# A change to a kernel

A Trainium2 kernel in raw Bass. Each change is traced through the code before it is run; then its result is given, and at the end why.

## The inputs

From the reference program:

~~~python
D_MODEL = 2048
BATCH = 1
SEQ = 256
DEPTH = 1
GRID_W = 64
CTX_LEN = 256
HA = 8
DK_A = 128
DV_A = 128
WK_A = HA * DK_A
WA = HA * DV_A
CHUNK_A = 64
POOL_WINDOWS = (2, 4, 8, 16)
N_POOL = 4
POOL_GW = 256
WB = N_POOL * POOL_GW
HQ = 8
HKV = 2
GQ = HQ // HKV
HD = 128
WC = HQ * HD
WINDOW = 128
BLOCK_Q = 128
ROPE_THETA = 10000.0
N_BRANCH = 3
BRANCH_W = 1024
D_FF = 4 * D_MODEL
N_ADA = 6
LN_EPS = 1e-5
RMS_EPS = 1e-6
ALPHA = (2.0 * DEPTH) ** 0.25
BETA = (8.0 * DEPTH) ** -0.25
COL_AQ = 0
COL_AI = COL_AQ + WK_A
COL_AG = COL_AI + WA
COL_AFF = COL_AG + WA
COL_AFB = COL_AFF + WK_A
COL_B = COL_AFB + WK_A
COL_CQ = COL_B + WB
COL_CK = COL_CQ + WC
COL_CV = COL_CK + HKV * HD
COL_GATE = COL_CV + HKV * HD
N_COLS = COL_GATE + N_BRANCH * D_MODEL
kernel_name = 'hybrid_dit_hgrn2_pool_swa_trunk'
_drawn_inputs = setup_inputs
def setup_inputs(seed: int = 0) -> dict:
    key = jax.random.key(seed)
    ks = jax.random.split(key, 20)
    def nrm(k, shape, s):
        return jax.random.normal(k, shape, jnp.float32) * s
    return {
        'x': nrm(ks[0], (BATCH, SEQ, D_MODEL), 1.0),
        'c': nrm(ks[1], (BATCH, D_MODEL), 1.0),
        'ctx': nrm(ks[2], (BATCH, CTX_LEN, D_MODEL), 1.0),
        'c_ctx': nrm(ks[3], (D_MODEL,), 1.0),
        'w_ada': nrm(ks[4], (DEPTH, D_MODEL, N_ADA * D_MODEL), 0.3 * D_MODEL ** -0.5),
        'b_ada': nrm(ks[5], (DEPTH, N_ADA * D_MODEL), 0.02),
        'w_in': nrm(ks[6], (DEPTH, D_MODEL, N_COLS), D_MODEL ** -0.5),
        'hgrn_lb': nrm(ks[7], (DEPTH, 2, WK_A), 0.1),
        'hgrn_norm': 1.0 + nrm(ks[8], (DEPTH, WA), 0.1),
        'pool_w': nrm(ks[9], (DEPTH, N_POOL, POOL_GW, POOL_GW), POOL_GW ** -0.5),
        'pool_scale': 1.0 + nrm(ks[10], (DEPTH, WB), 0.1),
        'attn_sink': nrm(ks[11], (DEPTH, HQ), 0.5),
        'w_branch': nrm(ks[12], (DEPTH, N_BRANCH, BRANCH_W, D_MODEL), BRANCH_W ** -0.5),
        'w_out': nrm(ks[13], (DEPTH, D_MODEL, D_MODEL), BETA * D_MODEL ** -0.5),
        'ln1_g': 1.0 + nrm(ks[14], (DEPTH, D_MODEL), 0.1),
        'ln1_b': nrm(ks[15], (DEPTH, D_MODEL), 0.02),
        'w_ff1': nrm(ks[16], (DEPTH, D_MODEL, D_FF), D_MODEL ** -0.5),
        'w_ff2': nrm(ks[17], (DEPTH, D_FF, D_MODEL), BETA * D_FF ** -0.5),
        'ln2_g': 1.0 + nrm(ks[18], (DEPTH, D_MODEL), 0.1),
        'ln2_b': nrm(ks[19], (DEPTH, D_MODEL), 0.02),
    }
def setup_inputs(seed=0):
    import zlib
    import numpy as np
    out = dict(_drawn_inputs(seed))
    spreads = {}
    factors = {'ctx': 8.0,
     'c_ctx': 8.0,
     'b_ada': 3.76,
     'hgrn_norm': 23.758,
     'pool_scale': 8.0,
     'attn_sink': 8.0,
     'ln1_b': 2.745,
     'ln2_b': 2.931}
    for name, (base, spread) in spreads.items():
        noise = np.random.default_rng([zlib.crc32(name.encode()), seed]).standard_normal(out[name].shape)
        drawn = base * np.exp(spread * noise) if base else spread * noise
        out[name] = jnp.asarray(drawn.astype(out[name].dtype))
    for name, factor in factors.items():
        out[name] = (out[name] * factor).astype(out[name].dtype)
    return out
~~~

## The kernel

This version passes the check below. Parts that the changes do not touch are left out, as marked.

~~~python
from contextlib import ExitStack
import numpy as np
import concourse.bass as bass
from concourse import mybir
F32 = mybir.dt.float32
F32R = mybir.dt.float32r
U8 = mybir.dt.uint8
ALU = mybir.AluOpType
ACT = mybir.ActivationFunctionType
AX = mybir.AxisListType.X
P = 128
D = 2048
T = 256
C = 256
KT = D // P
PW = 512
CK = 4
HEADS = 8
HD = 128
# ... lines 20 to 39 left out
class Stream:
# ... lines 41 to 43 left out
        self.split_order, self.halves = [], {}
        self.ring = RAW + EXTRA
        self.slots, self.uses, self.holder = [], [], []
    def add(self, kind, name, n, src, index, halves=2):
        self.place[name, n] = at = len(self.order)
        slot = at % self.ring
        before = [m for m in range(at) if self.slots[m] == slot]
        self.slots.append(slot)
        self.uses.append(len(before) + 1)
        self.holder.append(before[-1] if before else None)
        self.nth[name, n] = self.count[kind]
        self.count[kind] += 1
        self.order.append((kind, name, n, src, index))
        if kind == "s":
            self.split_order.append((name, n))
            first = sum(count for _, count in self.halves.values())
            self.halves[name, n] = (first, halves)
# ... lines 61 to 68 left out
    def split(self, name, n):
        return sum(self.halves[name, n])
# ... lines 71 to 85 left out
    for kt in range(KT):
# ... lines 87 to 90 left out
        if kt in (1, 5, 9, 14):
# ... lines 92 to 130 left out
ST = stream()
class Panels:
# ... lines 133 to 136 left out
        self.last, self.base, self.before, self.own = {}, {}, {}, {}
    def together(self, banks, order, who):
        for at, (name, n, h) in enumerate(order):
# ... lines 140 to 146 left out
        for name, own in banks.items():
# ... lines 148 to 152 left out
    def add(self, name, first, chunks, banks, who):
        for n in range(first, first + chunks):
            for h in range(2):
                if n == first + chunks - 1 and h == 1:
                    self.base[name, first] = self.blocks
                    self.blocks += len(banks)
                    self.last[ST.half(name, n, h)] = ("blk_done", self.blocks)
                else:
                    self.used += 1
                    self.last[ST.half(name, n, h)] = ("w_used", self.used)
        self.before[name, first] = [self.bank.get(b) for b in banks]
        self.own[name, first] = self.emptied[who]
        for b in banks:
            self.emptied[who] += 1
            self.bank[b] = (who, self.emptied[who])
SIDE = ("side 0", "side 1", "side 2", "side 3")
def panels():
    pn = Panels()
    four = (0, 1, 2, 3)
# ... lines 172 to 175 left out
        if step >= KEY_LAG and (step - KEY_LAG) % 4 == 3:
            order.append(("keys", (step - KEY_LAG) // 4, 0))
    pn.together({"vals": four, "keys": ("side 2", "side 3")}, order, "A")
    pn.add("vals", 4, 4, four, "A")
# ... lines 180 to 190 stand in the diff
            pn.add("gates", 24 * j + 6 * pp + 4, 2, (2, 3), "V")
    for i in range(4):
        pn.add("out", 4 * i, 4, (0, 1) if i % 2 == 0 else (2, 3), "V")
    for f in range(4):
        for i in range(4):
            pn.add("mlp", 32 * f + 4 * i, 4, (four, SIDE)[i % 2], "V")
        for i in range(4):
            pn.add("mlp", 32 * f + 16 + 4 * i, 4, (0, 1) if i % 2 == 0 else (2, 3), "V")
    return pn
PN = panels()
def build(nc, vecs, cst, rcnt, masks, xT, xtok, rows, w_ad1, w_ada, w_in, w_ck, w_cv, pool_w, w_br, w_out, w_f1, w_f2, outT):
    weights_of = {"w_ad1": w_ad1, "w_ada": w_ada, "w_in": w_in, "w_ck": w_ck, "w_cv": w_cv, "w_br": w_br, "w_out": w_out,
                  "w_f1": w_f1, "w_f2": w_f2}
    with ExitStack() as ctx:
        KB = 1024
# ... lines 206 to 208 left out
        def at(name, shape, off, dt=F32):
            return nc.alloc_sbuf_tensor_at(name, shape, dt, offset=base + int(off))
        slots = [at(f"raw{n}", [P, CK, PW], off * KB)
                 for n, off in enumerate((0, 8, 16, 24, 160, 168, 184, 208))]
        whi = at("whi", [P, 4, 2, PW], 32 * KB, F32R)
        wlo = at("wlo", [P, 4, 2, PW], 48 * KB, F32R)
        whi_end = at("whi_end", [P, 4, 2, PW], 128 * KB, F32R)
        wlo_end = at("wlo_end", [P, 4, 2, PW], 144 * KB, F32R)
        HALVES = ST.split(*ST.split_order[-1])
# ... lines 218 to 242 left out
        q_t = ctx_half("q_t", 0, HEADS)
        ya = ctx_half("ya", 8, HEADS)
        cq = ctx_half("cq", 24, HEADS)
        xb = ctx_half("xb", 16, HEADS)
# ... lines 247 to 284 left out
        ks = at("ks", [P, 2, T], 160 * KB)
        pin = at("pin", [P, 2, 272], 168 * KB)
        win = [at("win0", [P, 2, 272], 168 * KB + 2304), at("win1", [P, 2, 272], 168 * KB + 4608)]
        pd = at("pd", [P, HEADS, T], 176 * KB)
# ... lines 289 to 294 stand in the diff
        asum_hi = at("asum_hi", [P, PW], 216 * KB + 4 * K_COS, F32R)
        onesR = at("onesR", [P, P], 216 * KB + 4480, F32R)
        sg = at("sg", [P, 2, PW], 212 * KB)
        sq = at("sq", [P, 4, T], 212 * KB)
# ... lines 299 to 310 left out
        both = at("both", [P, 2, 2], 216 * KB + 5952)
        col = at("col", [P, 2, 8], 216 * KB + 6080)
        ones = at("ones", [P, P], 222 * KB)
        main = ctx.enter_context(nc.psum_tensor("main", [P, 4, 512], F32))
        side = ctx.enter_context(nc.psum_tensor("side", [P, 4, 512], F32))
        ADA_PS = 448
        def sem(name):
            return ctx.enter_context(nc.semaphore(name))
# ... lines 319 to 321 left out
        ended = {"w_used": sem("w_used"), "blk_done": sem("blk_done")}
        w_used, blk_done = ended["w_used"], ended["blk_done"]
        freed = {"A": sem("freed_by_act"), "V": sem("freed_by_dve")}
        (vec_in, mods_in, cst_in, mask_in, pool_ld, ax_ld, g1_ld, ln_ld, g2_ld, stored, silu_sig, silu_in, silu_hi, am_out, am_used,
# ... lines 326 to 338 stand in the diff
        def level_blocks(t, h):
            return t.rearrange("p e (n a h) -> p (e n) a h", a=2, h=h)
        def keys_of(unit):
            return slice(384, 512) if unit % 2 == 0 else slice(256, 384)
        def heads_of(it, b):
            first = (it % 2) * PW + HD * b
            return slice(first, first + HD)
        def cols(n):
            return slice(PW * n, PW * (n + 1))
# ... lines 348 to 355 left out
        def _(sp):
            for n, (kind, name, k, src, index) in enumerate(ST.order):
# ... lines 358 to 361 left out
                if ST.holder[n] is not None:
# ... lines 363 to 365 left out
                    elif was == "s":
                        sp.wait_ge(lo_made, ST.split(old, o))
# ... lines 368 to 380 left out
            for q in (1, 3):
                sp.wait_ge(y_out, q + 1)
                sp.dma_start(outT[0, :, cols(q)], res[:, 0, cols(q)]).then_inc(stored, 16)
            for n, q in enumerate((3, 2)):
                sp.wait_ge(row_out, n + 1)
                sp.dma_start(outT[1, :, cols(q)], res[:, 1, cols(q)]).then_inc(stored, 16)
            sp.wait_ge(y_out, 5)
            sp.dma_start(outT[1, :, cols(0)], res[:, 1, cols(0)]).then_inc(stored, 16)
        @block.scalar
        def _(act):
            A = nc.scalar.activation
            drain = nc.scalar.drain
            def split(name, n, halves=None):
                slot = ST.slot(name, n)
                act.wait_ge(raw_full[slot], ST.full(name, n))
                for h in halves or ST.halves_of(name, n):
                    q = ST.half(name, n, h)
                    if half_before(q):
                        which, count = half_before(q)
                        act.wait_ge(ended[which], count)
                    nc.scalar.copy(half_at(q)[0], slots[slot][:, 2 * h:2 * h + 2]).then_inc(hi_made, 1)
# ... lines 402 to 404 left out
            def blk(name, first, b):
                act.wait_ge(blk_done, PN.base[name, first] + b + 1)
# ... lines 407 to 409 left out
            A(sm[:].rearrange("p v k -> p (v k)"), vv[:, V_C:V_C + 2 * KT], ACT.Sigmoid).then_inc(silu_sig, 1)
            act.wait_ge(silu_in, 1)
            act.wait_ge(cleared, 1)
            nc.scalar.copy(sR[:, :, 0:2], sm[:].rearrange("p v k -> p k v")).then_inc(silu_hi, 1)
            def sums_out(n):
# ... lines 415 to 417 left out
                nc.scalar.copy(am[:, n % 2, 0:256], side[:, 1, 256 * (n % 2):256 * (n % 2) + 256]).then_inc(am_out, 1)
# ... lines 419 to 425 left out
            for kt in range(KT):
                sums_out(kt)
                modulated(kt)
                if kt == 0:
                    act.wait_ge(vals_in, 16)
                    nc.scalar.copy(whi[:, 0], slots[ST.slot("vals", 0)][:, 0:2]).then_inc(hi_made, 1)
# ... lines 432 to 440 left out
            def values_out(t):
                for b in range(4):
                    blk("vals", 4 * t, b)
                    nc.scalar.copy((vc, vl)[b // 2][:, b % 2, PW * t:PW * (t + 1)],
                                   main[:, b]).then_inc(freed["A"], 1)
            split("vals", 4)
            values_out(0)
            for b in range(2):
                blk("keys", 0, b)
                nc.scalar.copy(ak[:, b], side[:, 2 + b]).then_inc(freed["A"], 1)
# ... lines 451 to 455 left out
            for b in range(2):
                blk("cv", 0, b)
                nc.scalar.copy(av[:, 2 * b:2 * b + 2].rearrange("p a n -> p (a n)"),
                               main[:, 2 + b]).then_inc(freed["A"], 1)
            def key_copy(it):
                act.wait_ge(key_tr, it + 1)
                nc.scalar.copy(kcT[:], side[:, 0:2].rearrange("p a b -> p (a b)")).then_inc(key_cp, 1)
            def state_copy(it):
                act.wait_ge(st_ps, it + 1)
                nc.scalar.copy(st[:, 4 * it:4 * it + 4].rearrange("p a b -> p (a b)"), side[:, 2]).then_inc(st_cp, 1)
            def gate_log(it, b):
                L = zLs[b % 2]
                drain()
                A(L[:], z4[:, b], ACT.Abs)
                drain()
                A(L[:], L[:], ACT.Exp, scale=-1.0)
                drain()
                A(L[:], L[:], ACT.Ln, bias=1.0).then_inc(z_log, 1)
            def gate_keys(it, b):
                act.wait_ge(z_arg, it * 4 + b + 1)
                A(kctx[:, b], zLs[b % 2][:, 0:C], ACT.Exp).then_inc(key_in, 1)
            act.wait_ge(cleared, 2)
            nc.scalar.preload_act_table_set("natural_log_exp_and_others")
            for it in range(4):
# ... lines 480 to 489 left out
                for b in range(4):
                    if b == 3 and it:
                        gate_keys(it - 1, 3)
                    if b in (0, 3):
# ... lines 494 to 499 stand in the diff
                    key_copy(2)
                if k == 2:
                    state_copy(2)
                if 1 <= k < 5:
                    gate_keys(3, k - 1)
# ... lines 505 to 517 stand in the diff
                A(o_r[i], side[:, 0:2].rearrange("p a (c b) -> p (a c) b", b=T), ACT.Ln, scale=4.0 / HD,
                  bias=4.0 * RMS_EPS)
                drain()
                A(o_r[i], o_r[i], ACT.Exp, scale=-0.5).then_inc(o_rs, 1)
                nc.scalar.preload_act_table_set("exp_and_others")
            def level_scores(i, k):
# ... lines 524 to 526 left out
                for tile in range(2):
                    half = 1 - tile if LEVELS[k] == 128 else tile
                    last = nc.scalar.copy(pT[:, tile, :, half * P:(half + 1) * P],
                                          side[:, 2 * (k % 2) + tile].rearrange("p (e t) -> p e t", e=4))
                last.then_inc(lv_cp, 1)
# ... lines 532 to 537 stand in the diff
                nc.scalar.copy(ks[64:128, 0], ak[0:64, h, C:]).then_inc(at_sw, 1)
            nc.scalar.preload_act_table_set("exp_and_others")
            for i in range(2):
                for k in range(12):
                    split_after("mix", 12 * i + k)
                    if i and k == 0:
# ... lines 544 to 555 stand in the diff
                        act.wait_ge(lv_arg, i * 9 + k + 1)
                        t = lv[k % 2][:].rearrange("p a e t -> p (a e t)")
                        A(t, t, ACT.Exp).then_inc(lv_exp, 1)
                    if k == 9:
                        act.wait_ge(lv_sc, i * 9 + 8)
                        A(lv[1][:, 0], lf[:, 4 * i:4 * i + 4], ACT.Exp)
                        A(lv[1][:, 1], lf[:, 4 * i + 8:4 * i + 12], ACT.Exp).then_inc(o_exp, 1)
# ... lines 563 to 568 stand in the diff
                nc.scalar.copy(yR[j % 2][:, :, 0], (ya, xb, cq)[j]).then_inc(y_hi, 1)
            def sum_high(n):
                act.wait_ge(at_rot, 2)
                act.wait_ge(ada_used, n * 4 + 4)
                if n > 8:
                    act.wait_ge(asum_ps, n)
                nc.scalar.copy(asum_hi[:], asum[:]).then_inc(sum_hi, 1)
            def gate_out(j, pp):
                first = 24 * j + 6 * pp
                for t in range(2):
                    blk("gates", first, t)
                    A(sg[:, t], main[:, t], ACT.Tanh, scale=0.5).then_inc(freed["A"], 1)
            def attended(h, e):
                act.wait_ge(at_o, h * 4 + e + 1)
                nc.scalar.copy(cq[:, h * 4 + e], side[:, 3, 0:T]).then_inc(at_y, 1)
            def attend(h, k):
                u, odd = divmod(k - ATTEND - 2, 2)
                if not odd and 0 <= u < 8:
                    act.wait_ge(at_max, h * 8 + u + 1)
                    c = col[:, u % 2]
                    A(pr[:, u % 2], side[:, u % 2], ACT.Exp, bias=c[:, 2:3], scale=SCALE, accum_out=c[:, 3:4])
                    sink = h * 4 + (V_SINK + u // 2)
                    A(c[:, 4:5], vv[:, sink:sink + 1], ACT.Exp, bias=c[:, 2:3]).then_inc(at_exp, 1)
                u, odd = divmod(k - ATTEND - 4, 2)
                if not odd and 0 <= u < 8:
                    act.wait_ge(at_tr, h * 8 + u + 1)
                    nc.scalar.copy(prT[:, (u // 2) % 2, :, (u % 2) * P:(u % 2 + 1) * P],
# ... lines 596 to 599 left out
            def pools_out():
                for b in range(8):
                    act.wait_ge(pool_ps, b // 2 * 2 + 2 if b < 6 else b + 1)
                    A(xb[:, b], side[:, (b % 7) // 2, (b % 7) % 2 * T:(b % 7) % 2 * T + T], ACT.Identity,
                      scale=vv[:, V_PSC + b:V_PSC + b + 1]).then_inc(pool_y, 1)
# ... lines 605 to 631 left out
            def merged_hi(pp):
                act.wait_ge(m_tr, pp + 1)
                src = side[:, 2 * (pp % 2):2 * (pp % 2) + 2].rearrange("p a (c b) -> p (a c) b", b=T)
                nc.scalar.mul(mR[:, 4 * pp:4 * pp + 4, 0], src, 0.5).then_inc(m_hi, 1)
            for pp in range(4):
                for k in range(6):
# ... lines 638 to 644 left out
                    if pp < 2 and k == 4:
                        act.wait_ge(ax_ld, 16)
                        nc.scalar.mul(ax[:, pp], ax[:, pp], ALPHA).then_inc(ax_in, 1)
            nc.scalar.preload_act_table_set("natural_log_exp_and_others")
            for n in range(15):
                split_after("out", n)
                if n == 0:
                    act.wait_ge(blk_done, PN.base["gates", 70] + 2)
# ... lines 653 to 655 left out
            def inverse_std(n, t):
                act.wait_ge(var_in, 2 * n + t + 1)
                A(rs[:, t:t + 1], mv[:, t, 1:2], ACT.Ln, bias=LN_EPS)
                drain()
                A(rs[:, t:t + 1], rs[:, t:t + 1], ACT.Exp, scale=-0.5).then_inc(rs_out, 1)
            inverse_std(0, 0)
            act.wait_ge(nm_out, 1)
# ... lines 663 to 666 left out
            def h2_high(q, own, nth):
                act.wait_ge(h2_tr, nth + 1)
                if q >= 2:
                    act.wait_ge(h2_lo, 2 * q + 2)
# ... lines 671 to 676 left out
                affine(h2[:, 4 * q + 1, 0], 1).then_inc(h2_hi, 1)
# ... lines 678 to 680 left out
                affine(h4[:, q % 2, 3], 3).then_inc(h2_hi, 1)
            def hidden_in(f, i):
                if f or i:
                    act.wait_ge(hid_lo, 4 * f + i)
                for b in range(4):
                    blk("mlp", 32 * f + 4 * i, b)
                    nc.scalar.copy(sq[:, b], (main, side)[i % 2][:, b, 0:T]).then_inc(hid_in, 1)
            def hidden_high(f, i):
                act.wait_ge(hid_pos, 4 * f + i + 1)
                A(hid[:, 4 * i:4 * i + 4, 0], sq[:], ACT.Square).then_inc(hid_hi, 1)
# ... lines 691 to 702 left out
            for f in range(4):
                for n in range(32):
# ... lines 705 to 712 left out
                    if f == 1 and n == 1:
                        act.wait_ge(x1_done, 1)
# ... lines 715 to 717 left out
            act.wait_ge(y_out, 1)
            act.dma_start(outT[0, :, cols(0)], res[:, 0, cols(0)]).then_inc(stored, 16)
            act.wait_ge(y_out, 3)
            act.dma_start(outT[0, :, cols(2)], res[:, 0, cols(2)]).then_inc(stored, 16)
            inverse_std(1, 1)
            for n, q in enumerate((3, 2, 1)):
                act.wait_ge(scaled, n + 1)
                nc.scalar.copy(res[:, 1, cols(q)], side[:, q]).then_inc(row_out, 1)
            act.wait_ge(row_out, 3)
# ... lines 727 to 729 left out
        def _(pool):
            nc.gpsimd.memset(sR[:].rearrange("p k n -> p (k n)"), 0.0).then_inc(cleared, 1)
            pool.wait_ge(mask_in, 16)
            nc.gpsimd.tensor_copy(mk[:], mk_in[:]).then_inc(cleared, 1)
            TT = nc.gpsimd.tensor_tensor
# ... lines 735 to 741 left out
            def level_args(i, k):
                h = LEVELS[k]
                t = lv[k % 2]
                if h == 0:
                    for n in range(2):
                        own = slice(4 * i + 8 * n, 4 * i + 8 * n + 4)
# ... lines 748 to 790 left out
            def merge(j, pp):
                for t in range(2):
                    drain()
                    pool.wait_ge(freed["V"], PN.own["gates", 24 * j + 6 * pp + 4] + t + 1)
# ... lines 795 to 798 left out
            for n in range(4):
# ... lines 800 to 802 left out
                src, lo, hi = pin, 0, 272
                for step in range(n + 1):
# ... lines 805 to 807 left out
                    lo, hi = lo + left, hi - right
# ... lines 809 to 825 left out
            for n in range(16):
                pool.wait_ge(hid_hi, n + 1)
                TT(sq[:], sq[:], sq[:], ALU.mult)
                drain()
                own = slice(n % 4 * 4, n % 4 * 4 + 4)
                TT(hid[:, own, 1], sq[:], hid[:, own, 0].bitcast(F32), ALU.subtract).then_inc(hid_lo, 1)
        @block.vector
        def _(dve):
            TT, TS, STT = nc.vector.tensor_tensor, nc.vector.tensor_scalar, nc.vector.scalar_tensor_tensor
            drain = nc.vector.drain
            def split(name, n, halves=None):
                slot = ST.slot(name, n)
                for h in halves or ST.halves_of(name, n):
                    q = ST.half(name, n, h)
                    dve.wait_ge(hi_made, q + 1)
                    TT(half_at(q)[1], slots[slot][:, 2 * h:2 * h + 2], half_at(q)[0].bitcast(F32),
                       ALU.subtract).then_inc(lo_made, 1)
# ... lines 843 to 845 left out
            def blk(name, first, b):
                dve.wait_ge(blk_done, PN.base[name, first] + b + 1)
# ... lines 848 to 860 left out
            def sum_low(n):
                dve.wait_ge(sum_hi, n - 7)
                TT(asum_lo[:], asum[:], asum_hi[:].bitcast(F32), ALU.subtract).then_inc(sum_lo, 1)
# ... lines 864 to 909 left out
            def gate_block(it, b, backward):
# ... lines 911 to 915 left out
                STT(zm[:], z, 0.0, L[:], ALU.max, ALU.add)
                STT(z, z, 0.0, L[:], ALU.min, ALU.subtract)
# ... lines 918 to 936 left out
            for it in range(4):
                for k in range(4):
                    split_after("forget", 4 * it + k)
                    for _ in range(1 if it else 2):
                        ada_sum(done)
# ... lines 942 to 954 stand in the diff
                if LEVELS[k]:
                    TT(t[:, 0], t[:, 0], q_t[:, 4 * i:4 * i + 4], ALU.mult).then_inc(lv_op, 1)
                else:
                    TT(t[:, 1], t[:, 0], t[:, 1], ALU.add).then_inc(lv_op, 1)
# ... lines 959 to 969 left out
            def outputs(i):
# ... lines 971 to 973 left out
                for e in range(4):
                    last = STT(ya[:, i * 4 + e], o_r[i][:, e], vv[:, i * 4 + (V_NORM + e):i * 4 + (V_NORM + e + 1)],
                               ya[:, i * 4 + e], ALU.mult, ALU.mult)
                last.then_inc(y_done, 1)
            for i in range(2):
                for k in range(12):
                    if 1 <= k < 10:
                        level_operands(i, k - 1)
                    split_after("mix", 12 * i + k)
                    if i == k == 0:
                        dve.wait_ge(asum_ps, 8)
                        dve.wait_ge(cleared, 2)
# ... lines 986 to 989 left out
                    if k == 10:
                        dve.wait_ge(o_exp, i + 1)
                        q4 = q_t[:, 4 * i:4 * i + 4]
                        TT(lv[1][:, 0], lv[1][:, 0], q4, ALU.mult)
                        TT(lv[1][:, 1], lv[1][:, 1], q4, ALU.mult).then_inc(o_op, 1)
# ... lines 995 to 1009 stand in the diff
            nc.vector.tensor_copy(onesR[:], ones[:])
            STT(shift[:], sc2, 1.0, l1b, ALU.add, ALU.mult)
            drain()
            TT(sh2, sh2, shift[:], ALU.add)
            STT(sc2, sc2, 1.0, l1g, ALU.add, ALU.mult)
            def branch_low(j):
                dve.wait_ge(y_hi, j + 1)
                TT(yR[j % 2][:, :, 1], (ya, xb, cq)[j], yR[j % 2][:, :, 0].bitcast(F32),
                   ALU.subtract).then_inc(y_lo, 1)
            def branch_out(j, pp):
                first = 24 * j + 6 * pp + 4
                for t in range(2):
                    dve.wait_ge(freed["A"], PN.own["gates", first - 4] + t + 1)
                    blk("gates", first, t)
                    if j == 0:
                        STT(m_t[:, t, cols(pp)], sg[:, t], 1.0, main[:, 2 + t], ALU.add,
                            ALU.mult).then_inc(freed["V"], 1)
                    else:
# ... lines 1028 to 1030 left out
                        STT(gz[:, 2 * t:2 * t + 2], as_rows(sg[:, t]), 1.0, as_rows(main[:, 2 + t]),
                            ALU.add, ALU.mult).then_inc(freed["V"], 1)
# ... lines 1033 to 1074 left out
            def merged_lo(pp):
                dve.wait_ge(m_hi, pp + 1)
                src = side[:, 2 * (pp % 2):2 * (pp % 2) + 2].rearrange("p a (c b) -> p (a c) b", b=T)
                STT(mR[:, 4 * pp:4 * pp + 4, 1], src, 0.5, mR[:, 4 * pp:4 * pp + 4, 0].bitcast(F32),
                    ALU.mult, ALU.subtract).then_inc(m_lo, 1)
# ... lines 1080 to 1095 left out
            def out_rows(i, t):
                blk("out", 4 * i, t)
                out = res[:, t, cols(i)]
                TT(out.rearrange("p (a b) -> p a b", b=C), as_rows(main[:, 2 * (i % 2) + t]), in_rows(g1b, i),
                   ALU.mult).then_inc(freed["V"], 1)
# ... lines 1101 to 1104 left out
                if i == 3:
                    drain()
                    nc.vector.bn_aggr(mv[:, t], stat[:, t].rearrange("p a b -> p (a b)")).then_inc(var_in, 1)
            for n in range(15):
                split_after("out", n)
                if n == 0:
                    merged_lo(3)
                    dve.wait_ge(ax_in, 2)
# ... lines 1113 to 1119 left out
            dve.wait_ge(rs_out, 1)
            TS(nm[:, 0:1], mv[:, 0, 0:1], -1.0, rs[:, 0:1], ALU.mult, ALU.mult).then_inc(nm_out, 1)
            def h2_low(q, own, nth):
                src = side[:, 2 * (q % 2):2 * (q % 2) + 2].rearrange("p a (c b) -> p (a c) b", b=T)
                dve.wait_ge(h2_hi, 2 * nth + 1)
# ... lines 1125 to 1130 left out
                for h in range(2):
                    if h:
                        dve.wait_ge(h2_hi, 2 * nth + 2)
                    two = slice(4 * q + 2 * h, 4 * q + 2 * h + 2)
                    TT(h2[:, two, 1, own], h4[:, q % 2, 2 * h:2 * h + 2, own], h2[:, two, 0, own].bitcast(F32),
                       ALU.subtract).then_inc(h2_lo, 1)
            def hidden_out(f, i):
                for b in range(4):
                    dve.wait_ge(hid_in, 16 * f + 4 * i + b + 1)
                    TT(sq[:, b], sq[:, b], (main, side)[i % 2][:, b, T:2 * T], ALU.add).then_inc(freed["V"], 1)
                drain()
                nc.vector.tensor_scalar_max(sq[:], sq[:], 0.0).then_inc(hid_pos, 1)
            def ff_out(f, i, t):
                blk("mlp", 32 * f + 16 + 4 * i, t)
                src, out = main[:, 2 * (i % 2) + t], acc[:, t, cols(i)]
                if f == 0:
                    nc.vector.tensor_copy(out, src).then_inc(freed["V"], 1)
                elif f < 3:
                    TT(out, out, src, ALU.add).then_inc(freed["V"], 1)
                else:
                    out = res[:, t, cols(i)]
                    TT(out, src, g2b[:, cols(i)], ALU.mult).then_inc(freed["V"], 1)
            def ff_rows(i, t):
# ... lines 1154 to 1158 left out
                if i == 3:
                    drain()
                    nc.vector.bn_aggr(mv[:, t], stat[:, t].rearrange("p a b -> p (a b)")).then_inc(var_in, 1)
            def last_rows(t):
                dve.wait_ge(rs_out, 3)
                for q in range(4):
# ... lines 1165 to 1168 left out
                    STT(out, out, rs[:, t:t + 1], lnb[:, cols(q)], ALU.mult, ALU.add).then_inc(y_out, 1)
            def residual_rows(t, i):
# ... lines 1171 to 1177 left out
                if t == 1 and i == 3:
                    last.then_inc(x1_done, 1)
# ... lines 1180 to 1189 left out
            dve.wait_ge(rs_out, 2)
# ... lines 1191 to 1234 left out
            def centre(q):
                out = res[:, 1, cols(q)]
                return STT(out, out, mv[:, 1, 0:1], lng[:, cols(q)], ALU.subtract, ALU.mult)
            centre(3).then_inc(centred, 1)
            dve.wait_ge(rs_out, 4)
            TS(diag[:], cs[:, K_ID:K_ID + P], rs[:, 1:2], None, ALU.mult).then_inc(diag_made, 1)
            centre(2).then_inc(centred, 1)
            centre(1).then_inc(centred, 1)
# ... lines 1243 to 1245 left out
            STT(out, out, rs[:, 1:2], lnb[:, cols(0)], ALU.mult, ALU.add).then_inc(y_out, 1)
        @block.tensor
        def _(pe):
            mm = nc.tensor.matmul
            def bank(name, first, b):
                need = PN.before[name, first][b]
                if need:
                    pe.wait_ge(freed[need[0]], need[1])
            def half_ready(name, n, h):
                q = ST.half(name, n, h)
                pe.wait_ge(lo_made, q + 1)
                return q % 4
            def three(out, w_hi, w_lo, x_hi, x_lo, start, stop):
# ... lines 1259 to 1265 stand in the diff
                            ready(n, h)
                        par = half_ready(name, first + n, h)
# ... lines 1268 to 1278 stand in the diff
                            last.then_inc(w_used, 1)
# ... lines 1280 to 1287 stand in the diff
                for b in blocks:
                    if n == 0 and h == 0:
                        bank(name, first, b)
                    for j in range(2):
                        kt = 4 * n + 2 * h + j
                        mm(parts(ps, b)[:, :, TILES[0]], w_hi[:, j, P * b:P * (b + 1)], h2[:, kt, :, TILES[0]],
                           start=kt == 0, stop=False, skip_group_check=True)
            def wide(name, first, ps, ready=None, between=lambda k: None, apart=0):
                for n in range(4):
                    for h in range(2):
# ... lines 1298 to 1300 left out
                        w_hi, w_lo = half_at(ST.half(name, first + n, h))
                        for b in range(4):
                            if n == 0 and h == 0 and not apart:
                                bank(name, first, b)
                            for j in range(2):
                                kt, own = 4 * n + 2 * h + j, slice(P * b, P * (b + 1))
                                if n < apart:
                                    mm(parts(ps, b)[:, :, TILES[1]], w_hi[:, j, own], h2[:, kt, :, TILES[1]],
                                       start=False, stop=False, skip_group_check=True)
                                else:
                                    mm(ps[:, b], w_hi[:, j, own], h2[:, kt].rearrange("p v t -> p (v t)"),
                                       start=kt == 0, stop=kt == 15, skip_group_check=True)
                            for j in range(2):
                                kt, own = 4 * n + 2 * h + j, slice(P * b, P * (b + 1))
# ... lines 1315 to 1321 left out
            def tokens(name, first, chunks, banks, x, ready=None, between=lambda k: None, apart=0, second=None):
                def half(n, h, t):
                    half_ready(name, first + n, h)
                    w_hi, w_lo = half_at(ST.half(name, first + n, h))
                    if n == 0 and h == 0:
                        bank(name, first, t)
                    for j in range(2):
                        kt = 4 * n + 2 * h + j
                        start, stop = kt == 0, kt == 4 * chunks - 1
                        own = slice(P * t, P * (t + 1))
# ... lines 1332 to 1390 left out
            def value_unit(kt, b):
# ... lines 1392 to 1394 left out
                par = half_ready("vals", n, h)
# ... lines 1396 to 1403 left out
            def key_unit(kt, b):
                n, j = kt // 4, kt % 4
                par = half_ready("keys", n, 0)
                w_hi, w_lo = (w[:, par].rearrange("p a (c n) -> p (a c) n", c=2) for w in (whi, wlo))
                own = slice(P * b, P * (b + 1))
# ... lines 1409 to 1460 left out
            def ada_spread(n):
# ... lines 1462 to 1464 left out
                pe.wait_ge(sum_lo, n - 7)
                mm(side[:, 2], onesR[:], asum_hi[:], start=True, stop=False)
                mm(side[:, 2], onesR[:], asum_lo[:], start=False, stop=True).then_inc(asum_ps, 1)
            for n in range(4, 8):
                for h in range(2):
                    par = half_ready("vals", n, h)
# ... lines 1471 to 1475 left out
            for n in range(2):
                for h in range(2):
                    par = half_ready("cv", n, h)
                    w_hi, w_lo = (w[:, par].rearrange("p a (c n) -> p (a c) n", c=2) for w in (whi, wlo))
                    for b in range(2):
                        if n == 0 and h == 0:
                            bank("cv", 0, b)
                        for j in range(4):
                            kt = 8 * n + 4 * h + j
                            x, start, stop = (hC, hL)[b], kt == 0, kt == KT - 1
                            for tile in range(2):
                                out, own = main[:, 2 + b, 256 * tile:256 * (tile + 1)], slice(P * tile, P * (tile + 1))
                                mm(out, x[:, kt, 0, own], w_hi[:, j], start=start and tile == 0, stop=False,
                                   skip_group_check=tile == 1)
                                mm(out, x[:, kt, 0, own], w_lo[:, j], start=False, stop=False,
                                   skip_group_check=tile == 1)
                                last = mm(out, x[:, kt, 1, own], w_hi[:, j], start=False, stop=stop,
                                          skip_group_check=tile == 1)
# ... lines 1494 to 1523 left out
            def query(k):
# ... lines 1525 to 1553 left out
            def outputs(i):
                pe.wait_ge(lv_cp, i * 9 + 9)
                pe.wait_ge(o_op, i + 1)
                for e in range(4):
                    out = side[:, 2 + e // 2, T * (e % 2):T * (e % 2 + 1)]
                    own = slice(PW * i + HD * e, PW * i + HD * (e + 1))
# ... lines 1560 to 1780 left out
~~~

## The check

Each version is built for the chip and then run in the instruction-level simulator with its race detector on. The run must end, and the outputs must be finite and agree with the reference within bounds. A version can fail by a data race, a semaphore race, a deadlock, NaN or inf, wrong values, a read of memory that it has not written, or a refusal by the build. The simulator fills memory that was never written with NaN and refuses most reads of bytes that still belong to an earlier tile. The race detector takes semaphore waits and drains, with what follows from them, as order. Queue order serves between TensorE's matmuls and transposes, except in the row-tile case below; on another engine it does not order a compute instruction's write after an earlier compute instruction's read, whatever the distance. It also counts as data races, when nothing orders them, two engines on one PSUM bank and 32-partition quadrant, reads included; two matmuls from different row tiles of one tiling mode into one bank and quadrant; and two Pool instructions in which different Q7 cores both read or both write the same 16 partitions, the cores being counted from each operand's start partition. A wait on an engine's compute instruction covers its earlier compute instructions. Most reads of SBUF or PSUM bytes last written under another tensor's name are refused, padding included.

## Change 1, to the kernel above

~~~diff
--- before.py
+++ after.py
@@ -180,11 +180,11 @@
     pn.add("cv", 0, 2, (2, 3), "A")
     for it in range(4):
         pn.add("forget", 4 * it, 4, four, "A")
-    pn.add("query", 0, 4, four, "A")
+    pn.add("query", 0, 4, four, "V")
     pn.add("query", 4, 4, four, "V")
     for i in range(2):
-        for n, who in enumerate("VAV"):
-            pn.add("mix", 12 * i + 4 * n, 4, four, who)
+        for n in range(3):
+            pn.add("mix", 12 * i + 4 * n, 4, four, "V")
     for j in range(3):
         for pp in range(4):
             pn.add("gates", 24 * j + 6 * pp, 4, (0, 1), "A")
@@ -289,6 +289,7 @@
         ax = at("ax", [P, 2, D], 192 * KB)
         o_s = [cq[:, 4:8], lv[1][:, 0]]
         o_r = [xb[:, 4:8], lv[1][:, 1]]
+        zg = at("zg", [P, 4, T], 212 * KB)
         avg = at("avg", [P, 4, HD], 208 * KB)
         asum = at("asum", [P, PW], 210 * KB)
         asum_lo = at("asum_lo", [P, PW], 210 * KB, F32R)
@@ -326,13 +327,13 @@
          mods_made, h_hi, h_lo, z_log, z_arg, key_in, key_tr, key_cp, st_ps, st_cp, asum_ps, bc_used, lv_arg,
          lv_exp, lv_op, lv_sc, lv_cp, o_exp, o_op, o_ps, o_sq, o_ms, o_rs, y_done, gs_sig, at_sw, at_rot,
          at_v, at_sc, at_max, at_exp, at_norm, at_tr, at_cp, at_o, at_y, y_hi, y_lo, pool_diff, pool_ps, pool_y, m_done,
-         m_tr, m_hi, m_lo, ax_in, var_in, rs_out, nm_out, h2_tr, h2_hi, h2_lo, x1_done, hid_in, hid_pos, hid_hi, hid_lo, y_out, cleared, sum_hi, sum_lo, centred, diag_made, scaled, row_out, vals_in) = (
+         m_tr, m_hi, m_lo, ax_in, var_in, rs_out, nm_out, h2_tr, h2_hi, h2_lo, x1_done, hid_in, hid_pos, hid_hi, hid_lo, y_out, cleared, sum_hi, sum_lo, centred, diag_made, scaled, row_out, vals_in, half_in) = (
             sem(x) for x in (
             "vec_in mods_in cst_in mask_in pool_ld ax_ld g1_ld ln_ld g2_ld stored silu_sig silu_in silu_hi am_out am_used "
             "mods_made h_hi h_lo z_log z_arg key_in key_tr key_cp st_ps st_cp asum_ps bc_used lv_arg "
             "lv_exp lv_op lv_sc lv_cp o_exp o_op o_ps o_sq o_ms o_rs y_done gs_sig at_sw at_rot "
             "at_v at_sc at_max at_exp at_norm at_tr at_cp at_o at_y y_hi y_lo pool_diff pool_ps pool_y m_done "
-            "m_tr m_hi m_lo ax_in var_in rs_out nm_out h2_tr h2_hi h2_lo x1_done hid_in hid_pos hid_hi hid_lo y_out cleared sum_hi sum_lo centred diag_made scaled row_out vals_in").split())
+            "m_tr m_hi m_lo ax_in var_in rs_out nm_out h2_tr h2_hi h2_lo x1_done hid_in hid_pos hid_hi hid_lo y_out cleared sum_hi sum_lo centred diag_made scaled row_out vals_in half_in").split())
         n_done = [sem("n_done_first"), sem("n_done_second")]
         def head_blocks(t, g, h):
             return t[:, 4 * g:4 * g + 4].rearrange("p e (n a h) -> p (e n) a h", a=2, h=h)
@@ -494,6 +495,10 @@
                         drain()
                     blk("forget", 4 * it, b)
                     nc.scalar.copy(z4[:, b], main[:, b]).then_inc(freed["A"], 1)
+            def halves(name, first, out):
+                for b in range(4):
+                    blk(name, first, b)
+                    nc.scalar.copy(out[:, b], main[:, b, T:2 * T]).then_inc(half_in, 1)
             for k in range(8):
                 split_after("query", k)
                 if k == 1:
@@ -505,13 +510,12 @@
                 if k < 4:
                     gate_log(3, k)
                 if k == 3:
-                    for b in range(4):
-                        blk("query", 0, b)
-                        nc.scalar.copy(q_t[:, b], main[:, b, 0:T]).then_inc(freed["A"], 1)
+                    halves("query", 0, q_t[:, 0:4])
                 if k == 5:
                     key_copy(3)
                 if k == 6:
                     state_copy(3)
+            halves("query", 4, q_t[:, 4:8])
             def inverse_rms(i):
                 nc.scalar.preload_act_table_set("natural_log_exp_and_others")
                 act.wait_ge(o_ms, i + 1)
@@ -532,6 +536,7 @@
             def swap(h):
                 g4 = cq[:, 4 * h:4 * h + 4]
                 drain()
+                act.wait_ge(freed["V"], PN.own["mix", 12 * h + 4] + 4)
                 nc.scalar.copy(qs[0:64], g4[64:128])
                 nc.scalar.copy(qs[64:128], g4[0:64])
                 nc.scalar.copy(ks[0:64, 0], ak[64:128, h, C:])
@@ -544,12 +549,10 @@
                         inverse_rms(0)
                     if k == 3:
                         for b in range(4):
-                            blk("mix", 12 * i, b)
-                            A(ya[:, i * 4 + b], main[:, b, 0:T], ACT.Tanh, scale=0.5).then_inc(gs_sig, 1)
+                            act.wait_ge(freed["V"], PN.own["mix", 12 * i] + b + 1)
+                            A(ya[:, i * 4 + b], zg[:, b], ACT.Tanh, scale=0.5).then_inc(gs_sig, 1)
                     if k == 7:
-                        for b in range(4):
-                            blk("mix", 12 * i + 4, b)
-                            nc.scalar.copy(cq[:, i * 4 + b], main[:, b, 0:T]).then_inc(freed["A"], 1)
+                        halves("mix", 12 * i + 4, cq[:, 4 * i:4 * i + 4])
                     if k in (2, 3):
                         level_scores(i, k - 2)
                     if k < 9:
@@ -563,6 +566,9 @@
                     if k == 11:
                         act.wait_ge(o_ps, i + 1)
                         A(o_s[i], side[:, 2:4].rearrange("p a (c b) -> p (a c) b", b=T), ACT.Square).then_inc(o_sq, 1)
+                        if i:
+                            act.wait_ge(y_done, 1)
+                        halves("mix", 12 * i + 8, xb[:, 4 * i:4 * i + 4])
             swap(0)
             def branch_high(j):
                 act.wait_ge(*((y_done, 2), (pool_y, 8), (at_y, 8))[j])
@@ -942,13 +948,18 @@
                         done += 1
                     if it:
                         gate_block(it - 1, k, it == 3)
+            def sums(name, first, out):
+                before = first if name == "query" else 8 + first
+                for b in range(4):
+                    dve.wait_ge(half_in, before + b + 1)
+                    TT(out[:, b], out[:, b], main[:, b, 0:T], ALU.add).then_inc(freed["V"], 1)
             for k in range(8):
                 split_after("query", k)
                 if k < 4:
                     gate_block(3, k, True)
-            for b in range(4):
-                blk("query", 4, b)
-                nc.vector.tensor_copy(q_t[:, 4 + b], main[:, b, 0:T]).then_inc(freed["V"], 1)
+                if k == 3:
+                    sums("query", 0, q_t[:, 0:4])
+            sums("query", 4, q_t[:, 4:8])
             def level_operands(i, k):
                 t = lv[k % 2]
                 dve.wait_ge(lv_exp, i * 9 + k + 1)
@@ -995,15 +1006,15 @@
                     if 4 <= k < 11:
                         level_scores(i, k - 2)
                     if k == 3:
-                        for b in range(4):
-                            blk("mix", 12 * i, b)
-                            dve.wait_ge(gs_sig, i * 4 + b + 1)
-                            STT(ya[:, i * 4 + b], ya[:, i * 4 + b], 1.0, main[:, b, 0:T], ALU.add,
-                                ALU.mult).then_inc(freed["V"], 1)
+                        sums("mix", 12 * i, zg)
+                    if k == 4:
+                        dve.wait_ge(gs_sig, i * 4 + 4)
+                        out = ya[:, 4 * i:4 * i + 4]
+                        STT(out, out, 1.0, zg[:], ALU.add, ALU.mult)
+                    if k == 7:
+                        sums("mix", 12 * i + 4, cq[:, 4 * i:4 * i + 4])
                     if k == 11:
-                        for b in range(4):
-                            blk("mix", 12 * i + 8, b)
-                            nc.vector.tensor_copy(xb[:, i * 4 + b], main[:, b, 0:T]).then_inc(freed["V"], 1)
+                        sums("mix", 12 * i + 8, xb[:, 4 * i:4 * i + 4])
             l1g, l1b = vv[:, V_L1G:V_L1G + KT], vv[:, V_L1B:V_L1B + KT]
             sh2, sc2 = mods2[:, 0:KT], mods2[:, KT:2 * KT]
             drain()
@@ -1259,7 +1270,10 @@
                 mm(out, w_hi, x_hi, start=start, stop=False)
                 mm(out, w_hi, x_lo, start=False, stop=False)
                 return mm(out, w_lo, x_hi, start=False, stop=stop)
+            def parts(ps, b):
+                return ps[:, b].rearrange("p (v t) -> p v t", v=2)
             def features(name, first, x, lo, hi, ready=None, between=lambda k: None, middle=lambda k: None):
+                both = hi - lo == T
                 for n in range(4):
                     for h in range(2):
                         if ready is not None:
@@ -1268,11 +1282,21 @@
                         for b in range(4):
                             if n == 0 and h == 0:
                                 bank(name, first, b)
-                            for j in range(2):
-                                kt = 4 * n + 2 * h + j
-                                w_hi, w_lo = (w[:, par, j, P * b:P * (b + 1)] for w in (whi, wlo))
-                                last = three(main[:, b, 0:hi - lo], w_hi, w_lo, x[:, kt, 0, lo:hi], x[:, kt, 1, lo:hi],
-                                             kt == 0, kt == 15)
+                            own = slice(P * b, P * (b + 1))
+                            if both:
+                                for j in range(2):
+                                    kt = 4 * n + 2 * h + j
+                                    mm(parts(main, b), whi[:, par, j, own], x[:, kt, :, lo:hi],
+                                       start=kt == 0, stop=kt == 15, skip_group_check=True)
+                                for j in range(2):
+                                    kt = 4 * n + 2 * h + j
+                                    last = mm(main[:, b, 0:T], wlo[:, par, j, own], x[:, kt, 0, lo:hi],
+                                              start=False, stop=kt == 15, skip_group_check=True)
+                            else:
+                                for j in range(2):
+                                    kt = 4 * n + 2 * h + j
+                                    last = three(main[:, b, 0:hi - lo], whi[:, par, j, own], wlo[:, par, j, own],
+                                                 x[:, kt, 0, lo:hi], x[:, kt, 1, lo:hi], kt == 0, kt == 15)
                             if n == 3 and h == 1:
                                 last.then_inc(blk_done, 1)
                         if n < 3 or h == 0:
@@ -1280,8 +1304,6 @@
                         if h == 0:
                             middle(n)
                     between(n)
-            def parts(ps, b):
-                return ps[:, b].rearrange("p (v t) -> p v t", v=2)
             def ahead(name, first, ps, n, h, blocks):
                 pe.wait_ge(hi_made, ST.half(name, first + n, h) + 1)
                 w_hi, _ = half_at(ST.half(name, first + n, h))
~~~

### Trace

1. The diff, hunk by hunk.
- `panels()`: `query` 0 and all `mix` panels become owner "V", so their four main banks are now released through `freed["V"]`.
- `zg`: a new [P, 4, T] fp32 SBUF tensor at 212 KB, 4 KB per partition.
- Semaphores: `half_in` is appended to both the tuple and the name string.
- ACT: new `halves(name, first, out)` copies main columns T:2T and increments `half_in`.
- ACT query loop: k == 3 calls `halves("query", 0, q_t[:, 0:4])`, and after the loop comes `halves("query", 4, q_t[:, 4:8])`.
- `swap`: a wait on `freed["V"]` for panel `mix` 12h+4.
- ACT mix loop, k == 3: waits on `freed["V"]`, then Tanh from `zg` into `ya`; k == 7 calls `halves` into `cq`.
- ACT mix loop, k == 11: a `y_done` wait when i is 1, and `halves` into `xb`.
- DVE: new `sums` waits on `half_in`, adds main columns 0:T, increments `freed["V"]`; called for the query panels.
- DVE mix loop: `sums` at k == 3, 7 and 11; the ya product at k == 4.
- PE: `parts` moves up; `features` gains the `both` form with 512 moving columns.

2. Panel counters. The printed panels before `query` ("vals", "keys", "cv", "forget") belong to "A". So `emptied["V"]` is 0 at `query` 0 on those lines, and `own` is 0 for `query` 0, 4 for `query` 4, 8 for `mix` 0, 12 for `mix` 4, 16 for `mix` 8. An unseen V panel would shift both the counts and the increments equally.

3. PE `features`, first trip n = 0, h = 0, b = 0. The high-weight matmul at kt = 0 has `start=True` over `parts(main, b)`, 2 × 256 fp32 = 512 columns, exactly one 2 KiB bank. kt = 1 accumulates. Then the two `wlo` matmuls add into columns 0:T. On the last trip, kt = 14 and 15, the high terms finish and the low ones add, with `blk_done` on the last `wlo` matmul. The result is x_hi·w_hi + x_hi·w_lo in the first half and x_lo·w_hi in the second. Adding the halves gives the three products. Does the start clear another block's sum? The Trainium skill's PSUM page states that the first-matmul flag clears bits over the bank and written quadrants only; each b has its own bank. This arithmetic holds.

4. `query` 0 at ACT k == 3. For each b: `blk` waits, the copy reads main[:, b, T:2T] and writes q_t[:, b], and `half_in` reaches 1, 2, 3, 4. DVE `sums("query", 0, ...)` has `before = 0` and waits for 1 to 4. Each wait orders the ACT read of the bank before the DVE read of it; ACT's next copy is in another bank. `freed["V"]` then goes 1 to 4, and PE's `bank("query", 4, b)` waits for those before rewriting. A PSUM bank conflict is excluded here by these two waits.

5. `query` 4. ACT increments `half_in` to 5 through 8. DVE has `before = 4`, waits for 5 to 8, and takes `freed["V"]` to 8. Could ACT be stuck before that? At k = 4 it runs `gate_keys(3, 3)`, whose `z_arg` depends on `gate_block(3, 3)`; on DVE that stands ahead of `sums("query", 0, ...)` at k == 3. No cycle arises from it.

6. Same-engine read of q_t[:, 0:4] by DVE `level_operands(0, 0)`. The sums that wrote it are covered by a chain: `freed["V"]` 4, PE bank wait, `blk_done`, ACT `halves("query", 4, ...)`, then ACT's `lv_exp`, which DVE waits on. That is ordered.

7. `mix` 0, i = 0, k == 3. DVE runs `sums("mix", 12 * i, zg)` with `before = 8 + 0`, so its first wait is `dve.wait_ge(half_in, 9)`. Which instruction makes increment 9? The only increment of `half_in` is inside `halves`. Its calls, all of which must be added lines since the function is new, are `query` 0, `query` 4, `mix` 12i+4 at k == 7, and `mix` 12i+8 at k == 11. There is no call for `mix` 12i into `zg`.

8. Could the ninth increment come from `mix` 4 at k == 7? ACT must first pass its own k == 3: `act.wait_ge(freed["V"], PN.own["mix", 12 * i] + b + 1)`, that is `freed["V"]` ≥ 9. The hunk prints the whole body of that k == 3 branch: a loop with the wait and the Tanh, and nothing ahead of it but `inverse_rms(0)`, which belongs to the condition above. Increments of `freed["V"]` come from DVE instructions in panel order. After the eight from the query panels the next one is the `sums` addition for `mix` 0, b = 0, which stands behind the `half_in` ≥ 9 wait.

9. The cycle is therefore: DVE at `half_in` = 8 waits for 9; ACT, with `freed["V"]` = 8, waits for 9 and cannot reach the k == 7 copies. PE cannot help, because neither semaphore is incremented by it on the printed lines, and Pool's printed use of `freed["V"]` is a wait in `merge`. No alternative schedule exists, since each engine's stream is in fixed order.

10. Were the wait absent, `zg` would also have no first writer: `sums` reads `out[:, b]` before writing it, and no line copies main's second half into `zg`. Those bytes at 212 to 216 KB also lie in raw slot 7 (208 to 216 KB), so the read would be of another tensor's bytes or of unwritten memory. The wait stands in front of that read, so it is not met.

11. Remaining places. `swap` waits for `own["mix", 12h + 4] + 4` = 16 at h = 0, which the k == 7 `sums` would supply. At k == 11, `half_in` is expected at 17 to 20 while the calls made would have given only 13 to 16, the same missing four. The new ACT copies and DVE adds take one PSUM input and write fp32 SBUF, so they are legal operands. The `zg` space is an explicit placement, with `sg` and `sq` at the same offset used later.

12. Weighing: the missing fill of `zg` in step 7 is certain on every schedule and stops ACT and DVE at the first k == 3 of the mix loop. The unwritten `zg` read sits behind that same wait. Nothing printed before it, in the query phase or in `features`, shows a race or a refusal. The forecast is a deadlock between DVE waiting on `half_in` and ACT waiting on `freed["V"]`.

Verdict before the run: it deadlocks (chance of passing: 2 in 100).

### Result

The version deadlocked.

~~~text
DeadlockException: Deadlock detected!
simulate(): machine quiescent with 66 timeline(s) still parked — deadlock:
  core 0 I-1463: parked on SemWait { wait: SyncWait { sync_type: semaphore, id: 123, ant_name: Some("freed_by_dve"), wait_mode: sem_ge_imm, wait_value: Some(9), wait_reg: None }, receive_overhead_ns: 8 }
  core 0 I-3262: parked on SemWait { wait: SyncWait { sync_type: semaphore, id: 154, ant_name: Some("lv_sc"), wait_mode: sem_ge_imm, wait_value: Some(4), wait_reg: None }, receive_overhead_ns: 35 }
[cut]
~~~

## Trying a fix

Steps 7 to 9 found this fault. The parked `freed_by_dve` wait for 9 is ACT's first Tanh wait, and DVE needs `half_in` 9. ACT must fill `zg` at `k == 3`; the cut message also shows `lv_sc` 4, likely downstream. The other `sums` calls have matching `halves` calls.

~~~diff
--- before.py
+++ after.py
@@ -549,4 +549,5 @@
                         inverse_rms(0)
                     if k == 3:
+                        halves("mix", 12 * i, zg)
                         for b in range(4):
                             act.wait_ge(freed["V"], PN.own["mix", 12 * i] + b + 1)
~~~

The call supplies `half_in` 9 to 12, then 21 to 24 for `i == 1`, and makes 17 to 20 fit the third panel. The second fill of `zg` follows the first product through later `lv_op` increments and ACT's `lv_sc` wait at `k == 9`. The risk is a left-out user of the bytes at 212 KB, or a left-out wait tied to a panel's former owner; neither appears on the printed lines, so passing is likelier. Chance of passing: 77 in 100.

The patched version passed the check.

The run confirms that the `half_in` and `freed["V"]` waits now complete and that `zg` is filled without a reported race; it was not run on a chip. The patch cures the fault and takes back no part of the change. The forecast's worry about left-out users of the bytes at 212 KB, or waits tied to a former owner, was a guess that the pass did not bear out. No other place to mend shows.

## Why change 1 failed

The deciding rule is in the code: a wait cannot be met when every increment that could meet it sits behind that wait, on its own engine or through another engine's wait. Before the change ACT and DVE both waited for the first `mix` panel through `blk`, that is on PE's `blk_done`, and ACT's Tanh read `main` directly, so neither needed a copied half. The Trainium skill's page on debugging hangs lists unsatisfiable semaphore waits as a cause, so a chip would hang as well (not run).

The trace in hindsight. Step 7 decided it: it listed the calls of `halves` and found none for the panel whose `sums` waits for 9. Steps 8 and 9 closed the cycle, and the wait value in the message confirms the count in step 2, including that no unseen panel shifted it. Step 5 rested partly on left-out lines for `z_arg`; the stall at that value shows that the query phase was passed. Step 10 named a second fault, `zg` read with no first writer. It was not met in the failing run, and the patched version does not have it, because the same added line writes `zg`.

To carry over. When a result is split between a producer that copies one half and a consumer that adds the other, match each consumer call with a producer call for the same panel, and count the semaphore up to each wait in both engines' program order.
